# A change to a kernel

A Trainium2 kernel in raw Bass. Each change is traced through the code before it is run; then its result is given, and at the end why.

## The inputs

From the reference program:

~~~python
D_MODEL = 1024
BATCH = 1
SEQ = 256
DEPTH = 2
N_MIXERS = 2
PLE_DIM = 256
FFN_HIDDEN = ((8 * D_MODEL // 3 + 255) // 256) * 256
DA_HEADS = 8
DA_HEAD_DIM = D_MODEL // (2 * DA_HEADS)
Q_BLOCK = 128
NA_HEADS = 16
NA_HEAD_DIM = D_MODEL // NA_HEADS
GRID_W = 64
NA_KR = 8
NA_KC = 16
NORM_EPS = 1e-6
SUBLN_EPS = 1e-5
DEPTH_2 = 1
N_META = 16
D_MIX = D_MODEL
HEAD_DIM = 64
D_ATTN = D_MIX // 2
N_ATTN_HEADS = D_ATTN // HEAD_DIM
D_CONV = D_MIX - D_ATTN
N_CONV_GROUPS = D_CONV // HEAD_DIM
CONV_WIDTH = 3
D_FF = 4 * D_MODEL
EPS = 1e-5
NEG_INF = -1e30
D_IN_PROJ = 3 * D_ATTN + N_ATTN_HEADS + 3 * D_CONV
_drawn_inputs = setup_inputs
def setup_inputs(seed=0):
    out = dict(first_inputs(seed))
    for name, value in second_inputs(seed + 1).items():
        if name != "x":
            out[name + "_2"] = value
    return out
def setup_inputs(seed=0):
    import zlib
    import numpy as np
    out = dict(_drawn_inputs(seed))
    spreads = {}
    factors = {'norm_ple': 4.416,
     'da_lambda_k1': 8.0,
     'da_lambda_q2': 8.0,
     'out_norm_g_2': 3.834,
     'norm_mlp_g_2': 3.586,
     'final_norm_g_2': 2.697}
    for name, (base, spread) in spreads.items():
        noise = np.random.default_rng([zlib.crc32(name.encode()), seed]).standard_normal(out[name].shape)
        drawn = base * np.exp(spread * noise) if base else spread * noise
        out[name] = __import__('jax').numpy.asarray(drawn.astype(out[name].dtype))
    for name, factor in factors.items():
        out[name] = (out[name] * factor).astype(out[name].dtype)
    return out
~~~

## The kernel

This version passes the check below. Parts that the changes do not touch are left out, as marked.

~~~python
import math
from contextlib import ExitStack
import concourse.bass as bass
from concourse import mybir
ALU = mybir.AluOpType
ACT = mybir.ActivationFunctionType
F32 = mybir.dt.float32
F32R = mybir.dt.float32r
I32 = mybir.dt.int32
AX_X = mybir.AxisListType.X
P = 128
D = 1024
S = 256
TB = S // P
META = 16
T = META + S
KD = D // P
X0 = 64
XP = X0 + S
# ... lines 20 to 36 left out
        self.sem = sem
# ... lines 38 to 41 left out
def two_blocks_kernel(nc, t, out):
    ctx = ExitStack()
    with ctx:
# ... lines 45 to 117 left out
        xh = sb("xh", [P, KD, XP], F32R)
        xl = sb("xl", [P, KD, XP], F32R)
# ... lines 120 to 147 left out
        gain_rows = sb("gain_rows", [KD, P])
        gain_cols = sb("gain_cols", [P, KD])
        bias_q = sb("bias_q", [P, 16])
        bias_q8 = sb("bias_q8", [P, 8])
        wf_raw = sb("wf_raw", [P, KD, 8])
# ... lines 153 to 158 left out
        bank = [ctx.enter_context(nc.psum_tensor(f"bank{i}", [P, 512], F32)) for i in range(8)]
# ... lines 160 to 174 left out
        meta_gain = v_reg[0:META, 0:D]
# ... lines 176 to 197 left out
        wf_h = ah[:, :].rearrange("p (k m) -> p k m", k=KD)
        wf_l = al[:, :].rearrange("p (k m) -> p k m", k=KD)
        meta_s = k_reg[0:META, 0:D]
        meta_n = k_reg[0:META, D:2 * D]
        def tok(b):
            return slice(X0 + b * P, X0 + (b + 1) * P)
# ... lines 204 to 206 left out
        TURNS = []
        for l in range(3):
            TURNS += [(f"mix{l}", *k) for k in CB] + ([("meta", 0, 0)] if l == 0 else [])
# ... lines 210 to 214 left out
        for n in NORMS:
# ... lines 216 to 221 left out
            if n == "mix0":
                SQ.append(("meta", 0, 0))
                NRM.append(("meta", 0, 0))
# ... lines 225 to 233 left out
        turned = Order(sem("turned"), [k for k in TURNS if (k[0], k[2]) != ("att2", 1)])
        turned_hi = Order(sem("turned_hi"), TURNS)
        turned_lo = Order(sem("turned_lo"), TURNS)
# ... lines 237 to 326 left out
        def wait(eng, order, *key):
            eng.wait_ge(order.sem, order.nth(*key))
# ... lines 329 to 385 left out
        def _(pool):
# ... lines 387 to 403 left out
            pool.dma_start(meta_gain, t["norm_mix_g_2"][0].partition_broadcast(META)).then_inc(s_meta, 16)
            nc.gpsimd.memset(r_cols[:, 0:META], 1.0).then_inc(s_ident, 1)
# ... lines 406 to 456 left out
            wait(pool, turned, "mix1", 1, 1)
# ... lines 458 to 472 left out
            for b in range(2):
                link(nc.gpsimd.affine_select(out=causal[:, b, :], in_=causal[:, b, :], compare_op=ALU.is_ge,
                                             fill=MASKED, base=P * b + META, pattern=[[-1, T]],
# ... lines 476 to 485 left out
            for half in range(2):
                rows = head_rows(half)
                pool.wait_ge(s_qcopied, half + 1)
                nc.gpsimd.tensor_tensor(qx[rows, half:8:2, :], qx[rows, half:8:2, :],
                                        r_cols[rows, META:T].unsqueeze(1).to_broadcast([64, 4, S]),
# ... lines 491 to 500 left out
        def _(act):
# ... lines 502 to 507 left out
            def split_to(n):
                while split[0] < min(n, NU):
                    i = split[0]
                    act.wait_ge(s_raw[i % RAW], landed[i])
                    if i >= RING:
                        used(act, i - RING)
                    nc.scalar.activation(wh[:, i % RING, :], raw[:, i % RAW, :], ACT.Copy).then_inc(s_hi, 1)
                    split[0] += 1
            def square(name, b, c, junk, src=h):
                i = 4 * NORMS.index(name) + 2 * b + c
                nc.scalar.activation(junk, src[:, b, 512 * c:512 * c + 512], ACT.Square, scale=D ** -0.5,
                                     accum_out=stat[:, i:i + 1]).then_inc(sumsq.sem, 1)
            def squares_and_turns(stage, name, c):
                for b in range(TB):
                    i = 2 * c + b
                    wait(act, added, stage, c, b)
                    square(name, b, c, prob[:, i, :] if i < 3 else pt[:, 0, :])
                    turn_hi(name, b, c)
            def turn_hi(name, b, c):
                wait(act, turned, name, b, c)
                nc.scalar.activation(xh[:, 4 * c:4 * c + 4, tok(b)],
                                     turn_bank(name, b, c)[:, :].rearrange("p (k s) -> p k s", k=4),
                                     ACT.Copy).then_inc(turned_hi.sem, 1)
            def turns_hi(name, c):
                for b in range(TB):
                    turn_hi(name, b, c)
            def first_turn_hi(b, c):
                wait(act, turned, "mix0", b, c)
                for k in range(4):
                    ins = nc.scalar.activation(xh[:, 4 * c + k, tok(b)], turn_bank("mix0", b, c)[:, k * P:(k + 1) * P], ACT.Copy,
                                               scale=gain_cols[:, 4 * c + k:4 * c + k + 1])
                ins.then_inc(turned_hi.sem, 1)
            def split_blocks(u):
                for k in range(4):
                    if u == 0:
                        act.wait_ge(s_first[k], 16)
                    elif k == 0:
                        act.wait_ge(s_raw[u], landed[u])
                    nc.scalar.activation(wh[:, u, 512 * k:512 * k + 512], raw[:, u, 512 * k:512 * k + 512],
                                         ACT.Copy).then_inc(s_hi, 1)
                split[0] = u + 1
            act.dma_start(gain_rows[:, :], t["norm_mix"][0].rearrange("(k p) -> k p", p=P)).then_inc(s_gain_first, 16)
            act.wait_ge(s_gturned, 1)
            nc.scalar.activation(gain_cols[:, :], bank[3][:, 0:KD], ACT.Copy).then_inc(s_gcols, 1)
            act.wait_ge(s_gcols, 1)
            for b in range(TB):
                first_turn_hi(b, 0)
            split_blocks(0)
            for b in range(TB):
                first_turn_hi(b, 1)
            split_blocks(1)
            split_to(3)
            for b in range(TB):
                for c in range(2):
                    square("mix0", b, c, hn[:, b, 512 * c:512 * c + 512])
            act.wait_ge(s_meta, 32)
# ... lines 564 to 572 stand in the diff
                if s >= 16:
                    return
                g, b = s // 2, s % 2
                wait(act, shifted, l, s)
                if l < 2:
                    for m in range(2):
                        ins = nc.scalar.activation(prob[:, s % 3, 256 * m:256 * m + 256], prob[:, s % 3, 256 * m:256 * m + 256],
                                                   ACT.Exp, scale=-1.0, bias=row_neg[:, s % 3, m:m + 1],
                                                   accum_out=row_sum[:, b, 2 * g + m:2 * g + m + 1])
                    ins.then_inc(exped.sem, 1)
                else:
                    n = META + P * (b + 1)
                    nc.scalar.activation(prob_2(s, n), prob_2(s, n), ACT.Exp, scale=-1.0,
                                         bias=row_neg[:, s % 4, 0:1],
                                         accum_out=row_sum[:, b, g:g + 1]).then_inc(exped.sem, 1)
            def copy_turned(l, i):
                if not 0 <= i < 16:
                    return
                wait(act, p_turned, l, i)
                if i >= 2:
                    wait(act, valued, l, i - 2)
                n = (256, 512, P * (i % 2 + 2))[l]
                nc.scalar.activation(pt[:, i % 2, 0:n], bank[6][:, 0:n], ACT.Copy).then_inc(p_copied.sem, 1)
            def attention_step(l, s):
                if l < 2:
                    exponentials(l, s)
                    copy_turned(l, s - 2)
                else:
                    copy_turned(l, s - 2)
                    exponentials(l, s)
                e = s - 3
                if l == 0 and 0 <= e < 16 and e % 4 == 3:
                    g = e // 4
                    wait(act, valued, 0, e)
                    nc.scalar.activation(hn[:, :, 256 * g:256 * g + 256],
                                         bank[7][:, :].rearrange("p (b n) -> p b n", b=TB), ACT.Copy).then_inc(o_out0.sem, 1)
                    wait(act, o_out0, 0, g)
                    if g == 0:
                        wait(act, emb_turned, 0)
                    else:
                        wait(act, head_sq, 0, g - 1)
                    for b in range(TB):
                        for m in range(2):
                            at, col = P * (2 * b + m), 4 * b + 2 * (g % 2) + m
                            ins = nc.scalar.activation(p_in[:, at:at + P], hn[:, b, P * (2 * g + m):P * (2 * g + m + 1)],
                                                       ACT.Square, accum_out=hst_m[:, 8 * (g // 2) + col:8 * (g // 2) + col + 1])
                    ins.then_inc(head_sq.sem, 1)
            def spread_root(name, src):
                wait(act, r_spread, name)
                nc.scalar.activation(r_cols[:, META:T], src[:, 0:S], ACT.Copy).then_inc(r_ready.sem, 1)
            def feed_forward(l):
                n_it, kt, dn = ffn_shape[l]
                name = f"ffn{l}"
                for j in range(n_it):
                    u = first["up", l, j]
                    if j == 0:
                        squares_and_turns(f"wo{l}", name, 0)
                        squares_and_turns(f"wo{l}", name, 1)
                    split_to(u + 2 + 3)
                    for b in range(TB):
                        if j == 0:
                            wait(act, rooted, name)
                        if b == 0:
                            wait(act, up_done, l, j)
                        else:
                            used(act, u + 1)
                        if l < 2:
                            ins = nc.scalar.activation(e_s[:, b, 0:256], up_bank(j, b)[:, 0:256], ACT.Tanh,
                                                       scale=r_half[:, LATER.index(name), b:b + 1])
                        else:
                            ins = nc.scalar.activation(e_s[:, b, :], up_bank(j, b)[:, :], ACT.Relu)
                        ins.then_inc(act_e.sem, 1)
                    split_to(u + 2 + (dn if j else 0) + 3)
                    for b in range(TB):
                        wait(act, a_turned, l, j, b)
                        nc.scalar.activation(ah[:, 0:256 * kt].rearrange("p (k s) -> p k s", s=S)[:, :, b * P:(b + 1) * P],
                                             bank[6 + b][:, 0:kt * P].rearrange("p (k s) -> p k s", s=P),
                                             ACT.Copy).then_inc(a_hi.sem, 1)
                split_to(first["down", l, n_it - 1] + dn + 3)
            for l in range(LAYERS):
                def q_out(c):
                    if l == 0:
                        return
                    wait(act, q_scaled, l, c)
                    for m in range(2 * c, 2 * c + (4 if c == 0 else 2)):
                        ins = nc.scalar.activation(q_t[:, m, :], q_t[:, m, :], ACT.Identity, scale=HEAD_SCALE,
                                                   bias=bias_q8[:, m:m + 1])
                    ins.then_inc(q_ready.sem, 1)
                def v_copy(c):
                    used(act, first["v", 0, c])
                    cols = slice(256 * c, 256 * c + 256)
                    for b in range(TB):
                        ins = nc.scalar.activation(v_s[:, b, cols], part_bank("v", c)[:, S * b:S * b + S], ACT.Copy,
                                                   scale=rstd[:, b:b + 1])
                    ins.then_inc(v_ready.sem, 1)
                u = first["q", l, 0]
                split_to(u + 2 + 3)
                spread_root(f"mix{l}", bank[4])
                q_out(0)
# ... lines 672 to 677 stand in the diff
                        attention_step(l, s)
                    split_to(first[part, l, c] + 4)
                    if slot % 2 == 1 and part == "q":
                        q_out(c)
                    if slot % 2 == 1 and part == "v" and l == 0:
                        v_copy(c)
                turns_hi(f"att{l}", 0)
                for s in range(TAIL, 19):
                    attention_step(l, s)
                    if s == 16:
                        split_to(first["wo", l] + 4)
                if l == 1:
                    split_to(first["wo", l] + 1 + 4)
                turns_hi(f"att{l}", 1)
                split_to(first["wo", l] + 2 + 4)
                feed_forward(l)
                name = f"ple{l}"
                def pp_out(b):
                    if b == 0:
                        if l == 0:
                            act.wait_ge(s_near, 16)
                        wait(act, pp_done, l)
                    else:
                        used(act, first["pp", l])
                    for n in range(2):
                        ins = nc.scalar.activation(pp[:, b, 512 * n:512 * n + 512], pp_bank(b, n)[:, :], ACT.Copy, scale=0.5)
                    ins.then_inc(pp_ready.sem, 1)
                wait(act, sumsq, f"ffn{l}", 1, 1)
                squares_and_turns(f"dn{l}", name, 0)
                pp_out(0)
                pp_out(1)
                squares_and_turns(f"dn{l}", name, 1)
                split_to(first["gate", l] + 4)
                for n in range(2):
                    u = first["gate", l] + 2 * n
                    if n == 1:
                        turns_hi(f"mix{l + 1}", 0)
                    else:
                        split_to(u + 5)
                    for b in range(TB):
                        if n == 0:
                            wait(act, rooted, name)
                        if b == 0:
                            wait(act, summed, f"gt{l}", n)
                        else:
                            used(act, u + 1)
                            wait(act, sumsq, name, 1, 1)
                        if n == 1:
# ... lines 726 to 742 left out
            for b in range(TB):
                ins = nc.scalar.activation(h[:, b, :], w1[:, b, :], ACT.Copy, scale=r_one[:, b:b + 1])
# ... lines 745 to 748 left out
            for half in range(2):
                rows = head_rows(half)
                for m in range(2):
                    ins = nc.scalar.activation(qx[rows, 4 * m + half:4 * m + half + 3:2, :],
                                               bank[m][rows, :].rearrange("p (g s) -> p g s", g=2), ACT.Copy, scale=HEAD_SCALE)
# ... lines 754 to 757 left out
            for half in range(2):
                rows = head_rows(half)
                for m in range(4):
                    ins = nc.scalar.activation(kx[rows, 2 * m + half, :], bank[4 + m][rows, 0:T], ACT.Copy)
# ... lines 762 to 768 left out
            nc.scalar.activation(kx[64:72, 0:8:2, :], f_c[64:72, :].unsqueeze(1).to_broadcast([8, 4, T]),
                                 ACT.Copy).then_inc(s_kcum, 1)
# ... lines 771 to 785 left out
            for i in range(2):
                act.wait_ge(s_ynormed, i + 1)
                nc.scalar.activation(xh[:, 4 + 2 * i:6 + 2 * i, X0:XP], y_s[:, 2 * i:2 * i + 2, :],
                                     ACT.Copy).then_inc(turned_hi.sem, 1)
# ... lines 790 to 796 left out
        def _(pe):
# ... lines 798 to 805 left out
            def x_of(k, cols):
                return xh[:, k, cols], xl[:, k, cols]
            def need(name, b, c):
                wait(pe, turned_lo, name, b, c)
            def turn(name, b, c):
                if c == 1 and name != "mix0" and not name.startswith("att"):
                    need(name, b, 0)
# ... lines 813 to 816 left out
                ins.then_inc(turned.sem, 1)
# ... lines 818 to 823 left out
            def tokens_unit(u, kh, banks, name, first_kh, last_kh, cols=(tok(0), tok(1)), signal=None, fine=False):
                w_hi, w_lo = (w.rearrange("p (k n) -> p k n", k=4) for w in unit(u))
                for b, c in enumerate(cols):
                    if name and b < TB:
                        need(name, b, kh)
# ... lines 829 to 838 left out
            def features_unit(u, kh, dst, shared, cols, name, fine=False, free=None, signal=None):
                w_hi, w_lo = (w.rearrange("p (k n) -> p k n", k=4) for w in unit(u))
                for b in range(TB):
                    need(name, b, kh)
# ... lines 843 to 860 left out
            def first_pair(cols):
                for kh in range(2):
                    w_hi, w_lo = (w[:, kh, :].rearrange("p (k n) -> p k n", k=4) for w in (wh, wl))
                    for b in range(TB):
                        need("mix0", b, kh)
# ... lines 866 to 880 left out
            def score(l, s):
                if s < 16:
# ... lines 883 to 893 left out
                    else:
# ... lines 895 to 900 left out
                        n = META + P * (b + 1)
# ... lines 902 to 956 left out
            def feed_forward(l):
                n_it, kt, dn = ffn_shape[l]
                name = f"ffn{l}"
                def a_turn(j, b):
                    wait(pe, act_a, l, j, b)
                    if j >= 1:
                        wait(pe, a_lo, l, j - 1, b)
                    for k in range(kt):
                        ins = nc.tensor.transpose(bank[6 + b][:, k * P:(k + 1) * P],
                                                  a_s[:, b, k * P:(k + 1) * P], ident[:, :])
                    ins.then_inc(a_turned.sem, 1)
                def up(j, kh):
                    banks = [up_bank(j, b) for b in range(TB)]
                    return tokens_unit(first["up", l, j] + kh, kh, banks, name, 0, 1, signal=up_done.sem,
                                       fine=(j, kh) == (0, 0))
                for b in range(TB):
                    wait(pe, added, f"wo{l}", 0, b)
                first_unit(up(0, 0), name, (1, 4))
                run(up(0, 1))
                for j in range(1, n_it + 1):
                    if j < n_it:
                        if j >= 2:
                            for b in range(TB):
                                wait(pe, act_a, l, j - 1, b)
                        run(up(j, 0))
                        if j == 1:
                            for b in range(TB):
                                a_turn(0, b)
                        run(up(j, 1))
                    for d in range(dn):
                        w_hi, w_lo = (w.rearrange("p (k n) -> p k n", k=2) for w in unit(first["down", l, j - 1] + d))
                        last = j == n_it and d == dn - 1
                        parts = [(b, k, n) for b in range(TB) for k in range(2) for n in range(2)]
                        if last:
                            parts = [(b, k, n) for n in range(2) for b in range(TB) for k in range(2)]
                        for at, (b, k, n) in enumerate(parts):
                            if d == 0:
                                wait(pe, a_lo, l, j - 1, b)
                            cols = slice(S * (2 * d + k) + b * P, S * (2 * d + k) + (b + 1) * P)
                            ins = three(bank[2 * b + n][:, :], (ah[:, cols], al[:, cols]),
                                        (w_hi[:, k, 512 * n:512 * n + 512], w_lo[:, k, 512 * n:512 * n + 512]),
                                        j == 1 and d == 0 and k == 0, last and k == 1)
                            if at == 7:
                                ins.then_inc(s_used, 1)
                            elif last and k == 1:
                                ins.then_inc(summed.sem, 1)
                            if j < n_it and d == dn - 1 and at % 4 == 3:
                                a_turn(j, b)
# ... lines 1005 to 1011 stand in the diff
            for l in range(LAYERS):
                mix = f"mix{l}"
                if l == 0:
                    pe.wait_ge(s_gain_first, 16)
                    nc.tensor.transpose(bank[3][:, 0:KD], gain_rows[:, :], ident[0:KD, 0:KD]).then_inc(s_gturned, 1)
                    for c in range(2):
                        for b in range(TB):
                            pe.wait_ge(s_x[b], 16)
                            turn(mix, b, c)
                x_cols = slice(X0, XP)
                def quarter(part, c):
                    u = first[part, l, c]
                    dst = part_bank(part, c)
                    at = PARTS.index((part, c))
                    if at >= 3:
                        before, bc = PARTS[max(at - 4, 0)]
                        wait(pe, {"q": q_ready, "k": k_ready, "v": v_ready}[before], l, bc)
                    w_hi, w_lo = (w.rearrange("p (k n) -> p k n", k=KD) for w in unit(u))
                    for i in range(2):
                        half = slice(S * i, S * i + S)
                        for k in range(KD):
                            if part == "v":
                                need(mix, i, k // 4)
                                ins = three(dst[:, half], x_of(k, tok(i)), (w_hi[:, k, :], w_lo[:, k, :]),
                                            i == 0 and k == 0, k == KD - 1)
                            else:
                                ins = three(dst[:, half], (w_hi[:, k, i * P:(i + 1) * P], w_lo[:, k, i * P:(i + 1) * P]),
                                            x_of(k, x_cols), i == 0 and k == 0, k == KD - 1)
                        if i == 1:
                            ins.then_inc(s_used, 1)
                        yield
# ... lines 1043 to 1057 stand in the diff
                                                  p_s[:, b, k * P:(k + 1) * P], ident[:, :])
                ins.then_inc(emb_turned.sem, 1)
                def head_turns(c):
                    for b in range(TB):
                        if l == 0:
                            wait(pe, heads, 0, c, b)
                        else:
                            wait(pe, o_out, 1, 2 * c + 1)
                        turn(f"att{l}", b, c)
                def quarters():
                    for part, c in PARTS[2:]:
                        yield from quarter(part, c)
# ... lines 1070 to 1075 stand in the diff
                        head_turns(0)
                def wo_units(kh):
                    for n in range(2):
                        yield from tokens_unit(first["wo", l] + 2 * kh + n, kh, (bank[n], bank[2 + n]), f"att{l}", 0, 1,
                                               signal=summed.sem)
                wo_first = wo_units(0)
                for s in range(TAIL, 19):
                    attention_step(l, s)
                    if s in (15, 17):
                        next(wo_first)
                run(wo_first)
                head_turns(1)
                run(tokens_unit(first["wo", l] + 2, 1, (bank[0], bank[2]), f"att{l}", 0, 1, signal=summed.sem))
                last = tokens_unit(first["wo", l] + 3, 1, (bank[1], bank[3]), f"att{l}", 0, 1, signal=summed.sem)
                next(last)
                norm_turns(f"ffn{l}", 0)
                run(last)
                feed_forward(l)
                name = f"ple{l}"
                w_hi, w_lo = (w.rearrange("p (k n) -> p k n", k=2) for w in unit(first["pp", l]))
                for b in range(TB):
                    if b == 1:
                        norm_turns(name, 0)
                    for n in range(2):
                        for k in range(2):
                            cols = slice(512 + S * k + b * P, 512 + S * k + (b + 1) * P)
                            ins = three(pp_bank(b, n)[:, :], (ah[:, cols], al[:, cols]),
                                        (w_hi[:, k, 512 * n:512 * n + 512], w_lo[:, k, 512 * n:512 * n + 512]),
                                        k == 0, k == 1)
                    ins.then_inc(pp_done.sem if b == 0 else s_used, 1)
                norm_turns(name, 1)
                for n in range(2):
                    if n == 1:
                        wait(pe, pp_ready, l, 0)
                    for kh in range(2):
                        steps = tokens_unit(first["gate", l] + 2 * n + kh, kh,
                                            (bank[1], bank[3]) if n == 0 else (bank[4], bank[5]),
                                            name, 0, 1, signal=summed.sem)
                        if n == 1 and kh == 1:
                            next(steps)
                            norm_turns(f"mix{l + 1}", 0)
                        run(steps)
            every, x_cols = slice(X0 - META, XP), slice(X0, XP)
            first_unit(features_unit(first["in", "q"], 0, pair(0), True, x_cols, "mix2", fine=True), "mix2", (1, 2))
            run(features_unit(first["in", "q"] + 1, 1, pair(0), True, x_cols, "mix2"))
            for kh in range(2):
                run(features_unit(first["in", "k"] + kh, kh, lambda m: bank[4 + m][:, 0:T], False, every, "mix2"))
                if kh == 0:
                    spread_root("mix2", bank[2])
            wait(pe, r_ready, "mix2")
            for c, n in enumerate((P, P, META)):
                nc.tensor.matmul(bank[3][0:n, T + c:T + c + 1], r_cols[:, P * c:P * c + n], ident[:, 0:1], start=True, stop=True)
            pe.wait_ge(s_wf, 1)
            for k in range(KD):
                ins = three(bank[3][:, 0:T], (wf_h[:, k, :], wf_l[:, k, :]), x_of(k, every), k == 0, k == KD - 1)
            ins.then_inc(s_fdone, 1)
            chunks = (slice(X0 - META, X0 - META + P), slice(X0 - META + P, X0 - META + 2 * P), slice(XP - META, XP))
# ... lines 1133 to 1176 left out
            for at, _ in enumerate(tokens_unit(first["wo", 2] + 1, 0, (bank[1], bank[3]), "att2", 0, 1, fine=True)):
                if at == 3:
                    pe.wait_ge(s_yroot, 1)
                    need("att2", 1, 0)
# ... lines 1181 to 1186 left out
            need("att2", 1, 1)
# ... lines 1188 to 1194 left out
        def _(dve):
# ... lines 1196 to 1201 left out
            def split_to(n):
                while split[0] < min(n, NU):
                    i = split[0]
                    dve.wait_ge(s_hi, split_count(i))
                    nc.vector.tensor_tensor(wl[:, i % RING, :], raw[:, i % RAW, :],
                                            wh[:, i % RING, :].bitcast(F32), ALU.subtract).then_inc(s_lo, 1)
                    split[0] += 1
# ... lines 1209 to 1257 left out
            def turn_lo(name, b, c):
                wait(dve, turned_hi, name, b, c)
                dst = (slice(None), slice(4 * c, 4 * c + 4), tok(b))
                nc.vector.tensor_tensor(xl[dst], turn_bank(name, b, c)[:, :].rearrange("p (k s) -> p k s", k=4),
                                        xh[dst].bitcast(F32), ALU.subtract).then_inc(turned_lo.sem, 1)
# ... lines 1263 to 1283 left out
            def attention_step(l, s):
                if s < 16:
# ... lines 1286 to 1297 left out
                    else:
                        n = META + P * (b + 1)
# ... lines 1300 to 1304 left out
                if l == 0 and 0 <= i < 16:
# ... lines 1306 to 1311 left out
                    nc.vector.scalar_tensor_tensor(out=prob[:, i % 3, 0:256], in0=prob[:, i % 3, 0:256],
                                                   scalar=r_[:, 0:1], in1=prob[:, i % 3, 256:512],
                                                   op0=ALU.mult, op1=ALU.subtract).then_inc(mixed.sem, 1)
# ... lines 1315 to 1372 left out
            def feed_forward(l):
# ... lines 1374 to 1376 left out
                for j in range(n_it):
# ... lines 1378 to 1391 left out
                            nc.vector.scalar_tensor_tensor(out=a_s[:, b, :], in0=e_s[:, b, :],
                                                           scalar=r_sq[:, i_, b:b + 1], in1=up_bank(j, b)[:, :],
                                                           op0=ALU.mult, op1=ALU.mult).then_inc(act_a.sem, 1)
                    split_to(u + 2 + (dn if j else 0) + 3)
                    for b in range(TB):
                        wait(dve, a_hi, l, j, b)
                        v = (slice(None), slice(None), slice(b * P, (b + 1) * P))
                        nc.vector.tensor_tensor(al[:, 0:256 * kt].rearrange("p (k s) -> p k s", s=S)[v],
                                                bank[6 + b][:, 0:kt * P].rearrange("p (k s) -> p k s", s=P),
                                                ah[:, 0:256 * kt].bitcast(F32).rearrange("p (k s) -> p k s", s=S)[v],
                                                ALU.subtract).then_inc(a_lo.sem, 1)
                u = first["down", l, n_it - 1] + dn
                split_to(u + 3)
                def done(n, b):
                    if (n, b) == (1, 1):
                        used(dve, u - 1)
                    else:
                        wait(dve, summed, f"dn{l}", n, b)
                add_scale(f"dn{l}", f"ple{l}" if l < 2 else None, done)
            def first_turn_lo(b, c):
                wait(dve, turned_hi, "mix0", b, c)
                for k in range(4):
                    at = 4 * c + k
                    ins = nc.vector.scalar_tensor_tensor(out=xl[:, at, tok(b)],
                                                         in0=turn_bank("mix0", b, c)[:, k * P:(k + 1) * P],
                                                         scalar=gain_cols[:, at:at + 1], in1=xh[:, at, tok(b)].bitcast(F32),
                                                         op0=ALU.mult, op1=ALU.subtract)
                ins.then_inc(turned_lo.sem, 1)
            def split_blocks(u):
                for k in range(4):
                    at = slice(512 * k, 512 * k + 512)
                    dve.wait_ge(s_hi, 4 * u + k + 1)
                    nc.vector.tensor_tensor(wl[:, u, at], raw[:, u, at], wh[:, u, at].bitcast(F32),
                                            ALU.subtract).then_inc(s_lo, 1)
                split[0] = u + 1
            dve.wait_ge(s_gcols, 1)
            for b in range(TB):
                first_turn_lo(b, 0)
            split_blocks(0)
            for b in range(TB):
                first_turn_lo(b, 1)
            split_blocks(1)
            split_to(3)
            diagonal("mix0", row_roots("mix0", EPS))
            wait(dve, sumsq, "meta", 0, 0)
            dve.wait_ge(s_meta, 32)
            link(nc.vector.tensor_scalar(stat[0:META, 40:41], stat[0:META, 40:41], EPS_2, None, ALU.add))
            inv_root(rstd[0:META, 20:21], stat[0:META, 40:41])
# ... lines 1440 to 1448 stand in the diff
                                                     scale=1.0, scalar=0.0, op0=ALU.mult, op1=ALU.add,
                                                     accum_out=lam[:, m:m + 1])
                if m == 0:
                    link(ins)
            ins.then_inc(s_lamr, 1)
            dve.wait_ge(s_dist, 1)
            link(nc.vector.tensor_copy(dist_f, dist_i))
            link(nc.vector.tensor_scalar(dist_n, dist_f, -1.0, None, ALU.mult))
            link(nc.vector.tensor_tensor(dist_f, dist_f, dist_n, ALU.max))
            for hd in range(8):
                ins = nc.vector.tensor_scalar(near[:, hd, :], dist_f, -(2.0 ** -(hd + 1)), None, ALU.mult)
            link(ins)
            dve.wait_ge(s_lamr, 2)
            nc.vector.tensor_scalar(lam[:, 0:1], lam[:, 2:3], lam[:, 3:4], LAM_INIT, ALU.subtract, ALU.add).then_inc(s_lamr, 1)
            dve.wait_ge(s_lamr, 3)
            for l in range(LAYERS):
                def over_rms(dst, g, src):
                    return nc.vector.tensor_tensor(dst[:, g:g + 2, :], src[:, :].rearrange("p (g s) -> p g s", g=2),
                                                   r_cols[:, META:T].unsqueeze(1).to_broadcast([P, 2, S]), ALU.mult)
                def q_over_rms(c):
                    used(dve, first["q", l, c] + (1 if c == 0 else 0))
                    wait(dve, r_ready, f"mix{l}")
                    for i in range(2 if c == 0 else 1):
                        src = bank[i] if c == 0 else part_bank("q", c)
                        g = 2 * c + 2 * i
                        if l == 1:
                            ins = over_rms(q_t, g, src)
                        else:
                            ins = nc.vector.scalar_tensor_tensor(out=q_t[:, g:g + 2, :],
                                                                 in0=src[:, :].rearrange("p (g s) -> p g s", g=2),
                                                                 scalar=HEAD_SCALE,
                                                                 in1=r_cols[:, META:T].unsqueeze(1).to_broadcast([P, 2, S]),
                                                                 op0=ALU.mult, op1=ALU.mult)
                    ins.then_inc((q_ready if l == 0 else q_scaled).sem, 1)
                def k_out(c):
                    used(dve, first["k", l, c])
                    ins = over_rms(k_t, 2 * c, part_bank("k", c))
                    if l == 1:
                        link(ins)
                        for m in range(2 * c, 2 * c + 2):
                            ins = nc.vector.tensor_scalar(k_t[:, m, :], k_t[:, m, :], bias_q[:, 8 + m:9 + m], None, ALU.add)
                    ins.then_inc(k_ready.sem, 1)
                def v_out(c):
                    if l == 0:
                        return
                    used(dve, first["v", l, c])
                    cols = slice(256 * c, 256 * c + 256)
                    src = part_bank("v", c)[:, :].rearrange("p (b n) -> p b n", b=TB)
                    dve.wait_ge(s_bv, 16)
                    for b in range(TB):
                        at = 2 * NORMS.index("mix1") + b
                        ins = nc.vector.scalar_tensor_tensor(out=v_s[:, b, cols], in0=src[:, b, :], scalar=rstd[:, at:at + 1],
                                                             in1=bias_v[:, cols], op0=ALU.mult, op1=ALU.add)
                    ins.then_inc(v_ready.sem, 1)
                u = first["q", l, 0]
                split_to(u + 2 + 3)
                q_over_rms(0)
                split_to(first["k", l, 0] + 4)
                k_out(0)
# ... lines 1508 to 1513 stand in the diff
                    part, c = part_of_slot(slot)
                    for s in steps:
                        attention_step(l, s)
                    split_to(first[part, l, c] + 4)
                    if slot % 2 == 1:
                        {"q": q_over_rms, "k": k_out, "v": v_out}[part](c)
                    if slot == 14 and l == 0:
                        head_roots(0)
                    if slot == 15 and l == 0:
                        head_norms(0)
                turns_lo(f"att{l}", 0)
                for s in range(TAIL, 19):
                    attention_step(l, s)
                    if s == 16:
                        split_to(first["wo", l] + 4)
                if l == 1:
                    split_to(first["wo", l] + 1 + 4)
                if l == 0:
                    head_roots(1)
                    head_norms(1)
                turns_lo(f"att{l}", 1)
                split_to(first["wo", l] + 2 + 4)
                add_scale(f"wo{l}", f"ffn{l}", done_half(f"wo{l}", [first["wo", l] + 2, first["wo", l] + 3]))
                feed_forward(l)
                name = f"ple{l}"
                turns_lo(name, 0)
                turns_lo(name, 1)
                split_to(first["gate", l] + 4)
                late_roots(name, EPS, 1.0)
                for n in range(2):
                    if n == 1:
                        split_to(first["gate", l] + 6)
                        turns_lo(f"mix{l + 1}", 0)
                    else:
                        split_to(first["gate", l] + 5)
                    for b in range(TB):
                        wait(dve, gate_e, l, n, b)
                        if n == 0:
                            wait(dve, pp_ready, l, b)
                        link(nc.vector.scalar_tensor_tensor(out=prob[:, b, :], in0=prob[:, b, :], scalar=1.0,
                                                            in1=pp[:, b, 512 * n:512 * n + 512], op0=ALU.add,
                                                            op1=ALU.mult))
                        nc.vector.tensor_tensor(h[:, b, 512 * n:512 * n + 512], h[:, b, 512 * n:512 * n + 512],
                                                prob[:, b, :], ALU.add).then_inc(added.sem, 1)
                        wait(dve, added, f"gt{l}", n, b)
                        if l == 0:
                            scale_half("mix1", b, n)
                        else:
# ... lines 1562 to 1585 left out
            wf_twice = wf_raw[:, :, :].unsqueeze(2).to_broadcast([P, KD, 2, 8])
            link(nc.vector.tensor_copy(wf_out, wf_twice))
            nc.vector.tensor_tensor(wf_out_l, wf_twice, wf_out.bitcast(F32), ALU.subtract).then_inc(s_wf, 1)
# ... lines 1589 to 1597 left out
            nc.vector.tensor_copy(r_keys[0:META, 2:3], bank[3][0:META, T + 2:T + 3]).then_inc(s_rkeys, 1)
# ... lines 1599 to 1601 left out
            link(nc.vector.scalar_tensor_tensor(out=f_z, in0=f_z, scalar=0.0, in1=f_e, op0=ALU.min, op1=ALU.subtract))
# ... lines 1603 to 1606 left out
            def v_chunk(c):
# ... lines 1608 to 1611 left out
                rows = slice(0, META if c == 2 else P)
                nc.vector.tensor_scalar(vx[rows, c, :], bank[c][rows, :], r_keys[rows, c:c + 1], None,
                                        ALU.mult).then_inc(v_ready.sem, 1)
            def c_out(m):
                if m == 0:
                    wait(dve, q_scaled, 2, 1)
                    wait(dve, k_ready, 2, 1)
                    link(nc.vector.tensor_tensor(r_cols[:, META:T], r_cols[:, META:T], r_cols[:, META:T], ALU.mult))
# ... lines 1620 to 1631 left out
            def convolve(m):
                dve.wait_ge(s_cu, m + 1)
                link(nc.vector.tensor_scalar(y_s[:, m, :], cu[:, m, META:META + S], conv_w[:, 2, m:m + 1], None, ALU.mult))
                for w in (1, 0):
                    ins = nc.vector.scalar_tensor_tensor(out=y_s[:, m, :], in0=cu[:, m, META - 2 + w:META - 2 + w + S],
# ... lines 1637 to 1680 left out
            for i in range(2):
                wait(dve, turned_hi, "att2", i, 1)
                dst = (slice(None), slice(4 + 2 * i, 6 + 2 * i), slice(X0, XP))
                nc.vector.tensor_tensor(xl[dst], y_s[:, 2 * i:2 * i + 2, :], xh[dst].bitcast(F32),
                                        ALU.subtract).then_inc(turned_lo.sem, 1)
# ... lines 1686 to 1708 left out
~~~

## The check

Each version is built for the chip and then run in the instruction-level simulator with its race detector on. The run must end, and the outputs must be finite and agree with the reference within bounds. A version can fail by a data race, a semaphore race, a deadlock, NaN or inf, wrong values, a read of memory that it has not written, or a refusal by the build. The simulator fills memory that was never written with NaN and refuses most reads of bytes that still belong to an earlier tile.

## Change 1, to the kernel above

~~~diff
--- before.py
+++ after.py
@@ -564,9 +564,6 @@
             nc.scalar.activation(meta_n, meta_s, ACT.Square, scale=D ** -0.5,
                                  accum_out=stat[0:META, 40:41]).then_inc(sumsq.sem, 1)
             split_to(4)
-            wait(act, turned, "meta", 0, 0)
-            nc.scalar.activation(xh[:, :, X0 - META:X0], bank[6][:, 0:P].rearrange("p (k s) -> p k s", k=KD),
-                                 ACT.Copy).then_inc(turned_hi.sem, 1)
             act.wait_ge(s_lamr, 1)
             nc.scalar.activation(lam[:, 2:4], lam[:, 0:2], ACT.Exp).then_inc(s_lamr, 1)
             def exponentials(l, s):
@@ -672,6 +669,10 @@
                 split_to(first["k", l, 0] + 4)
                 wait(act, emb_turned, l)
                 nc.scalar.activation(ah[:, 512:1024], bank[6][:, :], ACT.Copy).then_inc(emb_hi.sem, 1)
+                if l == 0:
+                    wait(act, turned, "meta", 0, 0)
+                    nc.scalar.activation(xh[:, :, X0 - META:X0], bank[7][:, 0:P].rearrange("p (k s) -> p k s", k=KD),
+                                         ACT.Copy).then_inc(turned_hi.sem, 1)
                 for slot, steps in enumerate(STEPS):
                     part, c = part_of_slot(slot)
                     for s in steps:
@@ -1005,7 +1006,7 @@
             def meta_turn():
                 wait(pe, normed, "meta", 0, 0)
                 for k in range(KD):
-                    ins = nc.tensor.transpose(bank[6][:, META * k:META * k + META], meta_n[:, k * P:(k + 1) * P],
+                    ins = nc.tensor.transpose(bank[7][:, META * k:META * k + META], meta_n[:, k * P:(k + 1) * P],
                                               ident[0:META, 0:META])
                 ins.then_inc(turned.sem, 1)
             pe.wait_ge(s_ident, 1)
@@ -1043,15 +1044,14 @@
                 u = first["q", l, 0]
                 if l == 0:
                     first_pair(x_cols)
-                    meta_turn()
                 else:
                     first_unit(features_unit(u, 0, pair(0), True, x_cols, mix, fine=True), mix, (1, 2))
                     run(features_unit(u + 1, 1, pair(0), True, x_cols, mix))
                 spread_root(mix, bank[4])
                 run(quarter("k", 0))
+                if l == 0:
+                    meta_turn()
                 pe.wait_ge(s_emb, 16 * (l + 1))
-                if l == 0:
-                    need("meta", 0, 0)
                 for b in range(TB):
                     for k in range(2):
                         ins = nc.tensor.transpose(bank[6][:, S * k + b * P:S * k + (b + 1) * P],
@@ -1070,6 +1070,8 @@
                 for slot, _ in enumerate(quarters()):
                     if slot == 2:
                         wait(pe, emb_lo, l)
+                        if l == 0:
+                            need("meta", 0, 0)
                     for s in STEPS[slot]:
                         attention_step(l, s)
                     if slot == 17:
@@ -1440,9 +1442,6 @@
             nc.vector.scalar_tensor_tensor(out=meta_n, in0=meta_s, scalar=rstd[0:META, 20:21], in1=meta_gain,
                                            op0=ALU.mult, op1=ALU.mult).then_inc(normed.sem, 1)
             split_to(4)
-            wait(dve, turned_hi, "meta", 0, 0)
-            nc.vector.tensor_tensor(xl[:, :, X0 - META:X0], bank[6][:, 0:P].rearrange("p (k s) -> p k s", k=KD),
-                                    xh[:, :, X0 - META:X0].bitcast(F32), ALU.subtract).then_inc(turned_lo.sem, 1)
             dve.wait_ge(s_lamv, 64)
             for m in range(2):
                 ins = nc.vector.tensor_tensor_reduce(out=lam_out, in0=lams[:, 2 * m, :], in1=lams[:, 2 * m + 1, :],
@@ -1508,6 +1507,10 @@
                 wait(dve, emb_hi, l)
                 nc.vector.tensor_tensor(al[:, 512:1024], bank[6][:, :], ah[:, 512:1024].bitcast(F32),
                                         ALU.subtract).then_inc(emb_lo.sem, 1)
+                if l == 0:
+                    wait(dve, turned_hi, "meta", 0, 0)
+                    nc.vector.tensor_tensor(xl[:, :, X0 - META:X0], bank[7][:, 0:P].rearrange("p (k s) -> p k s", k=KD),
+                                            xh[:, :, X0 - META:X0].bitcast(F32), ALU.subtract).then_inc(turned_lo.sem, 1)
                 if l == 1:
                     dve.wait_ge(s_near, 16)
                 for slot, steps in enumerate(STEPS):
~~~

### Trace

1. Hunks in order.
   - ACT prologue: the copy of `bank[6]` to `xh[:, :, 48:64]` is removed, with its wait on `turned` meta.
   - ACT layer loop: the copy returns after `emb_hi`, guarded by `l == 0`, reading `bank[7][:, 0:P]`.
   - PE `meta_turn`: destination changes from bank 6 to bank 7.
   - PE layer loop: `meta_turn()` moves from after `first_pair` to after `run(quarter("k", 0))`. `need("meta", 0, 0)` before the embedding transposes goes.
   - PE slot loop: that `need` reappears at slot 2.
   - DVE prologue: the `xl[:, :, 48:64]` subtraction is removed, with its wait on `turned_hi` meta.
   - DVE layer loop: it returns after `emb_lo`, reading bank 7.

2. Semaphore counts. `TURNS` begins with four mix0 keys, then `("meta", 0, 0)`, so meta is the fifth increment of `turned`, `turned_hi` and `turned_lo`. PE issues four `turn(mix, b, c)`, then `meta_turn`, and its next `turned` increment is a head turn of att0 in or after the slots. ACT does four `first_turn_hi`, then the meta copy, then `turns_hi("att0", 0)`. DVE does four `first_turn_lo`, then meta, then `turns_lo("att0", 0)`. Embedding transposes use `emb_turned`, `emb_hi` and `emb_lo`. Each fifth increment is still meta, so the moved waits compare against the right values. `sumsq` and `normed` producers did not move.

3. Could the three queues block one another? PE: `first_pair`, `spread_root`, `quarter("k", 0)`, then `meta_turn`, which waits `normed` meta. DVE posts that early in its prologue, after `sumsq` meta and `s_meta`; ACT posts this `sumsq` before its `split_to(4)`. Neither needs the meta turn.
   DVE then continues with `s_lamv`, its reduces, and `dve.wait_ge(s_lamr, 2)`. ACT reaches `act.wait_ge(s_lamr, 1)` without the old `turned` wait and posts the Exp. So DVE enters the layer loop, and ACT reaches `spread_root("mix0", bank[4])`, both without meta turned.
   PE next waits `s_emb` and transposes into bank 6. ACT waits `emb_turned`, posts `emb_hi`, waits `turned` = 5, already issued ahead on PE, and posts `turned_hi` = 5. DVE waits `emb_hi`, posts `emb_lo`, waits `turned_hi` = 5 and posts `turned_lo` = 5.

4. The slot 2 wait. `quarters()` runs `PARTS[2:]` with two yields each, so slots 0 and 1 are `PARTS[2]` and slot 2 has issued the first half of `PARTS[3]`. There `at = 3`, with wait on `PARTS[max(-1, 0)]`, the q part: `q_over_rms(0)` on DVE precedes the embedding work. Unit needs: ACT and DVE have both run `split_to(first["k", 0, 0] + 4)` by then. The old slot 2 wait on `emb_lo` already held PE for the same DVE neighbourhood; the new wait asks for one instruction more on DVE and one on ACT, both fed by earlier PE work. No cycle in the printed waits. For a middle trip, slot 9, the condition `slot == 2` is false; at `l == 1` the guards drop all meta work.

5. Bank 7 before the new transposes. Does anything still read it? `turn_bank("mix0", b, c)` is not printed and may name bank 7. `first_pair` calls `need("mix0", b, kh)` for all four pairs; each `turned_lo` follows its `turned_hi`, so both readers of every mix0 bank are finished before `meta_turn`. Between lie `spread_root(mix, bank[4])` and `part_bank("k", 0)`. The latter is not printed, but the reuse wait (`at - 4`, from `at = 3`) fits a ring of four banks beginning with q's `bank[0]` and `bank[1]`, so bank 7 lies outside. The Trainium skill's PSUM page guards by bank and quadrant, so columns 0:128 of bank 7 demand bank-wide exclusion, which these waits give.

6. Bank 7 afterwards. In layer 0 it is the value accumulator: ACT reads `bank[7][:, :]` after `valued` at `e % 4 == 3`. When is the first value product written? `copy_turned(l, s - 2)` precedes it: the value product consumes `pt`, which comes from `p_turned` in bank 6. PE may first write bank 6 for probabilities only after `emb_lo`, at slot 2, and the value product comes after that turn. `need("meta", 0, 0)` stands on the same line of the queue, before `attention_step` of slot 2. The lines of PE's `attention_step` and `STEPS` are left out; scores in bank 7 are excluded because the accumulator occupies the whole bank over four steps.

7. Bank 6 without the old `need`. The embedding transposes write it after `first_pair`, where mix0 readers are complete; meta no longer touches it. ACT then DVE read it, ordered by `emb_turned` and `emb_hi`. ACT reading bank 7 while DVE reads bank 6 is a different-bank access, permitted by the same page. ACT and DVE reads of bank 7 are ordered by `turned_hi`.

8. Does `meta_n` survive longer? `meta_n = k_reg[0:META, D:2 * D]`, columns 1024:2048, and `k_reg` plausibly holds `k_t`, though that allocation is left out. `quarter("k", 0)` increments `s_used` before `meta_turn`, so DVE's `k_out(0)` can now run beside the transposes. That is the sharpest suspicion. `k_out(0)` writes `k_t[:, 0:2, :]`, two groups of 256, columns 0:512 if `k_t` starts at the region's base. These lie in `meta_s` (columns 0:1024), not in `meta_n`. `meta_s` was last read by ACT's Square, ordered by `sumsq`, and by DVE's own product, covered by DVE's later `dve.wait_ge(s_lamr, 3)`. Groups 4 and 5, columns 1024:1536, fall to `k_out(2)`, whose `used` increment is from a PE matmul after `meta_turn`. The TensorE page says matmuls complete in program order, and a PE transpose is a matmul. With that layout there is no overlap.

9. Other writers now ahead of the turn include DVE's `lam_out`, `dist_f`, `dist_n` and `near`. Their locations are left out; `near` is used through layer 0 attention beside `k_t`, so it is not in the K region. `meta_gain` in `v_reg` is read by DVE before `normed`, which PE waits on before the V quarters; `v_copy(0)` waits for their `used`. Ordered.

10. Destination columns 48:64 of `xh` and `xl`. Layers 0 and 1 read `x_cols = slice(X0, XP)` or `tok(b)`, from 64 up. The first printed matmul reader of 48:64 is `every` in the last layer, behind later `need` waits on `turned_lo`. Turned tokens write from 64 up as well.

11. Legality. Transpose input and identity keep their shapes, output [128, 16] fp32 at columns 16k, up to 128 of 512. ACT and DVE may read PSUM, and DVE has a single PSUM operand. Nothing new for the build.

12. Weighing: the riskiest new access is `meta_turn` reading `meta_n` while `k_out(0)` writes K; it is closed by `k_out`'s `k_t[:, 2c:2c+2]` against `D:2 * D`, given a base-aligned `k_t`. Bank 7's reuse is closed by `need("meta", 0, 0)` at slot 2. No printed wait is starved and no count shifts. The forecast is a pass, with the unseen region layout as the remaining doubt.

Verdict before the run: it passes the check (chance of passing: 86 in 100).

### Result

The version passed the check.

## Why change 1 passed

A near version deadlocked:

~~~text
DeadlockException: Deadlock detected!
simulate(): machine quiescent with 19 timeline(s) still parked — deadlock:
  core 0 I-2199: parked on SemWait { wait: SyncWait { sync_type: semaphore, id: 105, ant_name: Some("unit_lo"), wait_mode: sem_ge_imm, wait_value: Some(10), wait_reg: None }, receive_overhead_ns: 12 }
  core 0 I-473: parked on SemWait { wait: SyncWait { sync_type: semaphore, id: 121, ant_name: Some("shifted"), wait_mode: sem_ge_imm, wait_value: Some(16), wait_reg: None }, receive_overhead_ns: 8 }
[cut]
~~~

From that version to this one:

~~~diff
--- before.py
+++ after.py
@@ -564,4 +564,5 @@
             nc.scalar.activation(meta_n, meta_s, ACT.Square, scale=D ** -0.5,
                                  accum_out=stat[0:META, 40:41]).then_inc(sumsq.sem, 1)
+            split_to(4)
             act.wait_ge(s_lamr, 1)
             nc.scalar.activation(lam[:, 2:4], lam[:, 0:2], ACT.Exp).then_inc(s_lamr, 1)
~~~

The weak place is hunk 1. The block removed from ACT stood right beside `split_to(4)`, and that call must survive.

On DVE (hunk 6), `split_to(4)` stands before `dve.wait_ge(s_lamv, 64)` and the reduces that end in `ins.then_inc(s_lamr, 1)`. For unit 3, DVE waits on `s_hi` for ACT's high half. ACT's next wait is `act.wait_ge(s_lamr, 1)`. With `split_to(4)` ahead of that wait, ACT posts unit 3's `s_hi` first, DVE passes, and `s_lamr` follows.

The near version lacked only that ACT line. ACT then waited for `s_lamr`, DVE for `s_hi` of unit 3, and neither could move: ACT's later `split_to` calls come after the wait.

The message fits. Units 0 and 1 post four increments each and units 2 and 3 one each, so 10 is unit 3's count. I-2199, parked on `unit_lo` at 10, is likely PE waiting for DVE's low half of unit 3. The wait on `shifted` at 16 is likely a consequence. The printed part does not name the ACT and DVE pair.

The rule comes from the code: each queue is in order, so a producer must come before a wait whose increment depends on its consumer consuming that product.

The meta move itself holds: hunk 4's `meta_turn()` needs only `normed`, and hunk 5's `need("meta", 0, 0)` holds PE until both readers finish.

On a chip. No chip run of this version is shown, and a pass in the simulator leaves that open.

The trace in hindsight. The forecast was right. Step 3 decided it by walking the three queues, and step 6 closed the reuse of bank 7.

Step 3 has a gap at the real risk. It goes from `normed` to "DVE then continues with `s_lamv`" and passes over DVE's `split_to(4)`, which needs ACT's unit 3 before `s_lamr`. The pairing of the two calls was never checked.

Steps 5, 6, 8 and 9 rested on left-out lines: `turn_bank`, `part_bank`, PE's `attention_step` and the K region's layout. The pass shows no fault there in the simulator; it does not print those lines.

To carry over. When a block is removed beside a shared producer call such as `split_to(4)`, check that the call still comes before the next wait whose increment depends on the other engine consuming that product.
